# A change to a kernel

A Trainium2 kernel in raw Bass. Each change is traced through the code before it is run; then its result is given, and at the end why.

## The inputs

From the reference program:

~~~python
D_MODEL = 1024
BATCH = 1
SEQ = 512
DEPTH = 1
HG_HEADS = 8
HG_DK = 128
HG_DV = D_MODEL // HG_HEADS
HG_CHUNK = 64
RET_HEADS = 8
RET_DV = D_MODEL // RET_HEADS
RET_DK = RET_DV // 2
RET_CHUNK = 128
ROPE_BASE = 10000.0
EPS = 1e-6
HG_Q = HG_HEADS * HG_DK
HG_V = HG_HEADS * HG_DV
RET_Q = RET_HEADS * RET_DK
RET_V = RET_HEADS * RET_DV
SPLITS = [HG_Q, HG_Q, HG_V, HG_V, RET_Q, RET_Q, RET_V, RET_V, D_MODEL, D_MODEL]
D_IN = sum(SPLITS)
DEPTH_2 = 2
N_A_LAYERS = DEPTH_2 // 2
N_B_LAYERS = DEPTH_2 - N_A_LAYERS
CONV_WIDTH = 31
HEAD_DIM = 64
N_HEADS = D_MODEL // HEAD_DIM
N_KV_HEADS = N_HEADS // 4
GROUP = N_HEADS // N_KV_HEADS
WINDOW = 128
BLOCK = 128
N_BUCKETS = 32
MAX_DISTANCE = 128
D_FF = -(-8 * D_MODEL // (3 * 256)) * 256
NEG_INF = -1e30
_drawn_inputs = setup_inputs
def setup_inputs(seed=0):
    out = dict(first_inputs(seed))
    for name, value in second_inputs(seed + 1).items():
        if name != "x":
            out[name + "_2"] = value
    return out
def setup_inputs(seed=0):
    import zlib
    import numpy as np
    out = dict(_drawn_inputs(seed))
    spreads = {}
    factors = {'norm_g': 3.268,
     'b_ada': 3.12,
     'hg_lb_logits': 7.003,
     'hg_norm_g': 8.0,
     'ret_norm_g': 8.0,
     'conv_b_pw1_2': 3.627,
     'conv_ln_b_2': 3.868,
     'norm_kv_2': 4.274,
     'sinks_2': 8.0}
    for name, (base, spread) in spreads.items():
        noise = np.random.default_rng([zlib.crc32(name.encode()), seed]).standard_normal(out[name].shape)
        drawn = base * np.exp(spread * noise) if base else spread * noise
        out[name] = __import__('jax').numpy.asarray(drawn.astype(out[name].dtype))
    for name, factor in factors.items():
        out[name] = (out[name] * factor).astype(out[name].dtype)
    return out
~~~

## The kernel

This version passes the check below. Parts that the changes do not touch are left out, as marked.

~~~python
from contextlib import ExitStack
import numpy as np
import concourse.bass as bass
from concourse import mybir
F32 = mybir.dt.float32
F32R = mybir.dt.float32r
I32 = mybir.dt.int32
ACT = mybir.ActivationFunctionType
ALU = mybir.AluOpType
AX_X = mybir.AxisListType.X
P = 128
T = 512
# ... lines 13 to 26 left out
FF_PARTS = (8, 8, 6)
MIXED_PARTS = 2
def ff_order():
    order, starts = [], [sum(FF_PARTS[:part]) for part in range(len(FF_PARTS))]
    for part, n in enumerate(FF_PARTS):
# ... lines 32 to 35 left out
FF_ORDER, FF_STARTS = ff_order()
FF_PAIRS = len(FF_ORDER)
FF_MIXES = sum(FF_PARTS[:MIXED_PARTS]) // 2
HALF = KC // 2
TH = T // 2
PAIRED = tuple(c + h * HALF for c in range(HALF) for h in range(2))
# ... lines 42 to 62 left out
    done, bank, last, order, runs, n = {c: 0 for c in DVE_CHUNKS}, {}, {}, [], [], 0
# ... lines 64 to 85 left out
GROUP = P // FOLD
# ... lines 87 to 96 left out
    for layer in range(2):
# ... lines 98 to 121 left out
class Steps:
    def __init__(self, eng, sem):
        self.eng, self.sem = eng, sem
# ... lines 125 to 130 left out
    def mark(self, ins):
        ins.then_inc(self.sem, 1)
        self.local += 1
        return self.local
    def wait(self, local=None):
        v = self.base + (self.local if local is None else local)
        self.eng.wait_ge(self.sem, v if self.i is None else self.i * self.per + v)
    def done(self, ins):
        self.mark(ins)
        self.wait()
def program(nc, weights, ada_in, xT, x_turned, vec_in, sinks_in, rel_in, ret_tab, lvl_in, eye_in, tri_in, hot_in, ident_in, taps_in,
            rel_scratch, glu_scratch, outT):
    ctx = ExitStack()
    with ctx:
        def sb(name, shape, dt=F32, where=ctx):
            return where.enter_context(nc.sbuf_tensor(name, shape, dt))
        def sem(name):
            return ctx.enter_context(nc.semaphore(name))
# ... lines 149 to 154 left out
        xa_mix = sb("xa_mix", [P, 4, HALF, 2, TH], F32R, where=xa_mem)
# ... lines 156 to 172 left out
        sq = sb("sq", [P, 2, T])
        lnv = sb("lnv", [P, T])
        rstd = sb("rstd", [P, T])
        hbuf = sb("hbuf", [P, 4, T])
        sink = sb("sink", [P, AH])
        sink_neg = sb("sink_neg", [P, AH])
        first = ExitStack()
# ... lines 180 to 219 left out
        second = ExitStack()
# ... lines 221 to 226 left out
        res = sb("res", [P, KC, T], where=second)
# ... lines 228 to 268 left out
        gps = ctx.enter_context(nc.psum_tensor("gps", [P, SLOTS, T], F32))
        aps = ctx.enter_context(nc.psum_tensor("aps", [P, 4, T], F32))
# ... lines 271 to 276 left out
        evicted = [sem(f"evicted{j}") for j in range(SLOTS)]
# ... lines 278 to 292 left out
        made = sem("made")
# ... lines 294 to 373 left out
        mix_made = sem("mix_made")
        mix_high = sem("mix_high")
        mix_ready = sem("mix_ready")
        silu_ready = sem("silu_ready")
# ... lines 378 to 384 stand in the diff
        half_added = sem("half_added")
        y_ready = sem("y_ready")
        out_done = sem("out_done")
        def vcol(name, c=0):
# ... lines 389 to 409 left out
        products = [hbuf[:, 0, :], hbuf[:, 1, :], hbuf[:, 2, :], sq[:, 0, :], sq[:, 1, :]]
# ... lines 411 to 420 left out
        FIRST_SQUARES = [sq[:, 0, :], sq[:, 1, :]] + [hbuf[:, n, :] for n in range(4)]
        HALVES = (slice(0, TH), slice(TH, T))
        LAST_ROWS = [(c, HALVES[0]) for c in range(KC - 2)] + [(c, slice(0, T)) for c in range(KC - 2, KC)] + [(c, HALVES[1]) for c in range(KC - 2)]
        LAST_BANKS = (gps[:, 3, 0:TH], gps[:, 0, TH:])
        X_MIX, X_CONV_IN, X_PW2, X_KV, X_Q = range(5)
        UP_SUM, UP_ROW, GATE_ROW = ((aps[:, 2, 0:TH], gps[:, 2, 0:TH]), (aps[:, 3, 0:TH], gps[:, 3, 0:TH]), (gps[:, 0, :], gps[:, 1, :]))
        UP_ROWS = (aps[:, 2:4, 0:TH], gps[:, 2:4, 0:TH])
        NORM_BANK = gps[:, 1, :]
        MIX_BANKS, BLOCK_BANKS = aps[:, 0:2, :], aps[:, 2:4, :]
        MIX_T2, MIX_T3, MIX_T1, MIX_T4 = (MIX_BANKS[:, n // 2, n % 2 * TH:(n % 2 + 1) * TH] for n in range(4))
        SQUARES = [sq[:, 0, :], sq[:, 1, :]] + [squares[:, n, :] for n in range(5)] + [hbuf[:, 0, :]]
        def staged(f):
            return gps[:, 0:2, :] if f % FF_PAIRS == 0 else aps[:, 0:2, :]
        def block_bank(c):
            return hbuf[:, 2, :] if c == KC - 2 else BLOCK_BANKS[:, c % 2, :]
        def halves(ap):
            return ap.rearrange("p (a t) -> p a t", a=2)
        def blocks_of(w, s, sums=None):
            a, b = w[:, 2 * s, :], w[:, 2 * s + 1, :]
            made = {} if sums is None else {f"sum{n}": sums[:, s, at, :] for at, n in enumerate((1, 2, 4))}
            return {"w11": a[:, 0:T], "w12": a[:, T:], "diff": b[:, 0:T], "w22": b[:, T:], **made}
        hidden_mix = (xa_mix, xb_mix)
        def hid_single(m):
            at = 3 * 4 * TH if m == 0 else 4 * TH + (m - 1) * 2 * TH
            return (hid_bottom if m == 0 else hid_top)[:, at:at + 2 * TH].rearrange("p (h t) -> p h t", h=2)
        def hid_double(m):
            at = m * 4 * TH if m < 3 else 0
            return (hid_bottom if m < 3 else hid_top)[:, at:at + 4 * TH].rearrange("p (b h t) -> p b h t", b=2, h=2)
        def hid_mix(layer, m, h):
            return hidden_mix[layer][:, :, m, h, :].rearrange("p (a b) t -> p a b t", a=2)
# ... lines 451 to 456 stand in the diff
        U_KEYS = 7
        U_SC = (8, 9)
        U_STATE = 10
        U_AV = ((11, 12), (22, 23))
# ... lines 461 to 464 left out
        def _(sp):
# ... lines 466 to 481 left out
            with sp.Fori(1, START["pw2"]) as i:
# ... lines 483 to 502 left out
            def loads(first, last):
                with sp.Fori(first, last) as i:
# ... lines 505 to 512 left out
            def ffn(layer):
                f0, up, down = layer * FF_PAIRS, START[f"up{layer}"], START[f"down{layer}"]
# ... lines 515 to 527 left out
        def _(pool):
            TT = nc.gpsimd.tensor_tensor
            for j in range(SLOTS):
                pool.sem_inc(lo_ready[j], 1)
            def w_low(I, j):
                pool.wait_ge(hi_ready[j], I + 1)
                TT(w_lo[:, j, :], w_raw[:, j, :], w_hi[:, j, :].bitcast(F32), ALU.subtract).then_inc(lo_ready[j], 1)
            for j in range(3):
                w_low(0, j)
            with pool.Fori(0, PAIRS) as p:
                def head_low(e, r):
                    pool.wait_ge(osq_high, p * 4 + (2 * e + r + 1))
                    TT(osq_lo[:, r, :], hbuf[:, 2 + r, :], osq_hi[:, r, :].bitcast(F32), ALU.subtract).then_inc(osq_low, 1)
# ... lines 541 to 548 left out
            TT(lead_lo, mixed[:, 0, :], lead_hi.bitcast(F32), ALU.subtract).then_inc(lead_ready, 1)
            w_low(START["w_out"], 3)
            with pool.Fori(START["w_out"] + 1, START["pw1"]) as i:
# ... lines 552 to 555 left out
            def tap(i):
# ... lines 557 to 560 left out
                if c == SHARED_CHUNK and k == SHARED_AT:
                    pool.wait_ge(conv_done, TAPS_END.index(c) + 1)
# ... lines 563 to 577 left out
            total = hbuf[:, 3, :]
            pool.wait_ge(tap_added, TAPS - 1)
            pool.wait_ge(conv_done, TAPS_END.index(DVE_CHUNKS[0]) + 1)
# ... lines 581 to 584 left out
            pool.sem_inc(diff_low, 1)
            def lows(first, last):
                with pool.Fori(first, last) as i:
                    for j in range(SLOTS):
                        w_low(i, j)
            def pair_low(I, f, s):
                raw, hi, lo = blocks_of(w_raw, s), blocks_of(w_hi, s, sum_hi), blocks_of(w_lo, s, sum_lo)
                pool.wait_ge(hi_ready[2 * s], I + 1)
                TT(lo["w11"], raw["w11"], hi["w11"].bitcast(F32), ALU.subtract).then_inc(first_low, 1)
                pool.wait_ge(raw_in[2 * s + 1], I * 16 + 16)
                pool.wait_ge(diff_low, f + 1)
                TT(diff[:], raw["w11"], raw["diff"], ALU.subtract).then_inc(diff_made, 1)
                TT(lo["w12"], raw["w12"], hi["w12"].bitcast(F32), ALU.subtract).then_inc(lo_ready[2 * s], 1)
                pool.wait_ge(diff_high, f + 1)
                TT(lo["diff"], diff[:], hi["diff"].bitcast(F32), ALU.subtract).then_inc(diff_low, 1)
                pool.wait_ge(hi_ready[2 * s + 1], I + 1)
                TT(lo["w22"], raw["w22"], hi["w22"].bitcast(F32), ALU.subtract).then_inc(lo_ready[2 * s + 1], 1)
            def add_squares(n, first, last):
                for m in range(first, last):
                    pool.wait_ge(sq_ready, KC * n + m + 1)
# ... lines 605 to 610 stand in the diff
                add_squares(norm, 1, 5)
# ... lines 612 to 620 stand in the diff
            lows(START["kv"], START["up1"])
            ffn(1)
        @block.scalar
        def _(act):
            own = Steps(act, act_own)
            def w_high(I, j):
                act.wait_ge(raw_in[j], I * 16 + 16)
                act.wait_ge(tile_done[j], I + 1)
                nc.scalar.copy(w_hi[:, j, :], w_raw[:, j, :]).then_inc(hi_ready[j], 1)
# ... lines 630 to 637 left out
            def rms_square(n, c, src):
                if c >= 2:
                    act.wait_ge(sum_done, SUMS[n] - KC + c - 1)
                nc.scalar.activation(sq[:, c % 2, :], src, ACT.Square).then_inc(sq_ready, 1)
            def rms_finish(n, out=rstd, bank=aps[:, 0, :]):
# ... lines 643 to 645 left out
            def gain_high(dst, c, gain):
                nc.scalar.mul(dst[:, c, :], res[:, c, :], gain(c)).then_inc(xh_ready, 1)
# ... lines 648 to 660 left out
            act.wait_ge(made, 1)
# ... lines 662 to 664 left out
            for c in range(KC):
                bank = shift_banks[c % len(shift_banks)]
                act.wait_ge(shift_parts, c + 1)
                nc.scalar.copy(shift_rows[:, c % 2, :], bank[:, 0:P]).then_inc(shift_copied, 1)
                act.wait_ge(shift_full, c + 1)
                own.mark(nc.scalar.activation(mod[:, c:c + 1], bank[:, P:P + 1], ACT.Identity, bias=vcol("b_ada", c)))
                act.wait_ge(h_ready, c + 1)
                own.wait()
                nc.scalar.activation(xa_hi[:, c, :], hbuf[:, c % 4, :], ACT.Identity, bias=mod[:, c:c + 1]).then_inc(xh_ready, 1)
# ... lines 674 to 678 left out
            with act.Fori(0, PAIRS) as p:
# ... lines 680 to 687 left out
                def decays(e):
# ... lines 689 to 691 left out
                    nc.scalar.activation(hbuf[:, 1, :], cum[:, e, :], ACT.Exp).then_inc(decay_ready, 1)
                def keys_by_token(u, dst):
                    nc.scalar.copy(dst[:].rearrange("p n k -> p (n k)"), bank(u)[:, 0:3 * P]).then_inc(taken[u % 4], 1)
                def head_square(e, r):
                    nc.scalar.activation(hbuf[:, 2 + r, :], bank(U_AV[e][r]), ACT.Square).then_inc(osq_ready, 1)
                    act.wait_ge(osq_ready, p * 4 + (2 * e + r + 1))
                    nc.scalar.copy(osq_hi[:, r, :], hbuf[:, 2 + r, :]).then_inc(osq_high, 1)
# ... lines 699 to 714 left out
                for e in range(2):
                    nc.scalar.activation(sq[:, e, :], chunk(2 + e), ACT.Sigmoid).then_inc(q_sig, 1)
# ... lines 717 to 861 left out
            for c in range(KC):
                act.wait_ge(h_ready, KC + c + 1)
                nc.scalar.activation(xa_hi[:, c, :], hbuf[:, c % 4, :], ACT.Silu, bias=vcol("ln_b", c)).then_inc(xh_ready, 1)
                nc.scalar.activation(conv[:, c, :], hbuf[:, c % 4, :], ACT.Silu, bias=vcol("ln_b", c)).then_inc(silu_done, 1)
            raw, high = [blocks_of(w_raw, s) for s in range(2)], [blocks_of(w_hi, s, sum_hi) for s in range(2)]
            def first_row_high(I, s):
                act.wait_ge(raw_in[2 * s], I * 16 + 16)
                act.wait_ge(tile_done[2 * s], I + 1)
                nc.scalar.copy(w_hi[:, 2 * s, :], w_raw[:, 2 * s, :]).then_inc(hi_ready[2 * s], 1)
            def last_block_high(I, s):
                act.wait_ge(raw_in[2 * s + 1], I * 16 + 16)
                act.wait_ge(tile_done[2 * s + 1], I + 1)
                nc.scalar.copy(high[s]["w22"], raw[s]["w22"]).then_inc(hi_ready[2 * s + 1], 1)
            def sums_high(I, f, s):
                act.wait_ge(tile_done[2 * s + 1], I + 1)
                act.wait_ge(sum_made, 3 * f + 2)
                nc.scalar.copy(sum_hi[:, s, 0:2, :], staged(f)).then_inc(sum_high, 1)
            def last_sum_high(f, s):
                act.wait_ge(sum_made, 3 * f + 3)
                nc.scalar.copy(high[s]["sum4"], staged(f)[:, 0, :]).then_inc(sum_high, 1)
            def diff_to_high(I, f, s):
                act.wait_ge(diff_made, f + 1)
                act.wait_ge(tile_done[2 * s + 1], I + 1)
                nc.scalar.copy(high[s]["diff"], diff[:]).then_inc(diff_high, 1)
            def copied(f, step, dst, src):
                act.wait_ge(product_done, 4 * f + step)
                nc.scalar.copy(dst, src).then_inc(partial_copied, 1)
            def residual_mix(layer, phase, n, x_mix, first_ahead=0):
                gain = lambda c: vcol("norm_ffn", layer * KC + PAIRED[c])
                up, f0 = START[f"up{layer}"], layer * FF_PAIRS
                def scale(c):
# ... lines 893 to 898 left out
                    nc.scalar.mul(block_bank(c), res[:, PAIRED[c], :], gain(c)).then_inc(scaled, 1)
                def top_high(m):
                    nc.scalar.mul(x_blocks[:, 0, m, 0, :], res[:, PAIRED[2 * m], 0:TH], gain(2 * m)).then_inc(block_high, 1)
                def bottom_high(m):
                    nc.scalar.mul(x_blocks[:, 1:3, m, 0, :], halves(res[:, PAIRED[2 * m + 1], :]), gain(2 * m + 1)).then_inc(block_high, 1)
# ... lines 904 to 908 left out
                def mixes_high(m):
                    act.wait_ge(mix_made, HALF * layer + m + 1)
                    nc.scalar.copy(x_mix[:, :, m, 0, :], MIX_BANKS.rearrange("p a (b t) -> p (a b) t", t=TH)).then_inc(mix_high, 1)
                def square(c):
                    nc.scalar.activation(SQUARES[c], res[:, PAIRED[c], :], ACT.Square).then_inc(sq_ready, 1)
# ... lines 914 to 943 left out
                sums_high(up, f0, 0)
                last_block_high(up, 0)
                diff_to_high(up, f0, 0)
# ... lines 947 to 949 left out
                last_sum_high(f0, 0)
# ... lines 951 to 954 left out
                act.wait_ge(sum_low, 2 * f0 + 2)
                copied(f0, 1, GATE_ROW[0][:, 0:TH], UP_ROW[0])
                act.wait_ge(mix_made, HALF * layer + HALF)
                for n in range(2):
                    nc.scalar.copy(x_mix[:, 2 * n:2 * n + 2, HALF - 1, 0, :], halves(MIX_BANKS[:, n, :])).then_inc(mix_high, 1)
                square(7)
            residual_mix(0, "pw2", RMS_FF0, xb_mix, first_ahead=1)
            def ffn(layer, hidden, norm, n_next, gain=None, dst=None):
                f0, up, down = layer * FF_PAIRS, START[f"up{layer}"], START[f"down{layer}"]
# ... lines 964 to 981 stand in the diff
                    copied(f, 1, GATE_ROW[s][:, 0:TH], UP_ROW[s])
                for n in range(FF_PAIRS):
# ... lines 984 to 990 stand in the diff
                    else:
                        w_high(down, 0)
                    if kind == "up":
                        silu(up + (n - 1) // 2, 1 - s)
                    if n > 1:
                        first_copy(f, I, s)
# ... lines 997 to 1004 stand in the diff
                        sums_high(I1, f + 1, s1)
                    if more:
                        last_block_high(I1, s1)
                        diff_to_high(I1, f + 1, s1)
                    else:
                        w_high(down, 1)
                    copied(f, 4, GATE_ROW[s][:, TH:], UP_ROW[s])
                    if more:
                        last_sum_high(f + 1, s1)
                    if n == 0:
                        rms_finish(norm, bank=NORM_BANK)
# ... lines 1016 to 1028 stand in the diff
                    band = bass.AP(rel_scratch.tensor, P - 1, [[REACH, P], [P * (REACH + 1), AH], [1, BAND]])
                    act.dma_start(bias[:], band).then_inc(bias_in, 16)
                residual(f"down{layer}", n_next, gain, dst, chunks=KC - layer)
            ffn(0, xa_hi, RMS_FF0, RMS_ATTN, lambda c: vcol("norm_kv", c), xb_hi)
            I = START["kv"]
# ... lines 1034 to 1043 left out
            act.sem_inc(tile_done[2], 1)
            ahead(I, 3)
            for t in range(NT):
                ins = nc.scalar.mul(vtok[:, t, :], gps[:, 2 + t // 2, (t % 2) * 2 * P:(t % 2 + 1) * 2 * P], r_col[:, 1, t:t + 1])
                if t % 2:
                    ins.then_inc(evicted[2 + t // 2], 1)
            def probs_out(c):
                for e in range(2):
                    hh = 2 * c + e
                    act.wait_ge(pt_full, hh + 1)
                    nc.scalar.copy(pT[:, e, 0:4, :], aps[:, 2 * e, :].rearrange("p (n t) -> p n t", t=P))
                    nc.scalar.copy(pT[:, e, 4:7, :], aps[:, 2 * e + 1, 0:3 * P].rearrange("p (n t) -> p n t", t=P))\
                      .then_inc(pt_ready, 1)
            def attention_high(c):
                act.wait_ge(o_full, c + 1)
                nc.scalar.copy(xb_hi[:, c, :], gps[:, c % SLOTS, :]).then_inc(o_hi, 1)
# ... lines 1060 to 1082 left out
            for h, cols in enumerate(HALVES):
                act.wait_ge(half_added, h + 1)
                nc.scalar.activation(sq[:, 1, cols], res[:, KC - 1, cols], ACT.Square).then_inc(sq_ready, 1)
                act.wait_ge(sum_done, SUMS[RMS_LAST] + h)
                own.done(nc.scalar.activation(lnv[:, cols], aps[:, h, cols], ACT.Ln, bias=eps_col[:], scale=1.0 / D))
                nc.scalar.activation(rstd[:, cols], lnv[:, cols], ACT.Exp, scale=-0.5).then_inc(rstd_ready, 1)
        @block.vector
        def _(dve):
            own = Steps(dve, dve_own)
            TT, TS, STT = nc.vector.tensor_tensor, nc.vector.tensor_scalar, nc.vector.scalar_tensor_tensor
# ... lines 1093 to 1096 left out
            for j in range(SLOTS):
                dve.sem_inc(evicted[j], 1)
                dve.sem_inc(taken[j], 1)
            dve.sem_inc(gates_used, 1)
            dve.sem_inc(mixed_ready, 1)
            dve.sem_inc(rows_free, 2)
            def x_build(src, gain, hi, lo):
                dve.wait_ge(rstd_ready, RMS_LN + 1)
                def h(c):
                    STT(by_tile(hbuf[:, c % 4, :]), by_tile(src[:, c, :]), gain(c), rows_of, ALU.mult, ALU.mult).then_inc(h_ready, 1)
                for c in range(3):
                    h(c)
                for c in range(KC):
                    dve.wait_ge(silu_done, c + 1)
                    TT(lo[:, c, :], src[:, c, :], hi[:, c, :].bitcast(F32), ALU.subtract).then_inc(x_ready, 1)
                    if c + 3 < KC:
                        h(c + 3)
            def gain_low(b, c, gain, hi, lo):
                dve.wait_ge(xh_ready, KC * b + c + 1)
                STT(lo[:, c, :], res[:, c, :], gain(c), hi[:, c, :].bitcast(F32), ALU.mult, ALU.subtract).then_inc(x_ready, 1)
            own.done(nc.vector.memset(lnv[:, 0:P], 1.0))
            TT(ones_r[:], lnv[:, 0:P], lnv[:, 0:P], ALU.mult)
            nc.vector.memset(eps_col[:], EPS).then_inc(made, 1)
# ... lines 1120 to 1173 left out
            with dve.Fori(0, PAIRS) as p:
# ... lines 1175 to 1213 left out
                def carried(u, dst, order, decay=None):
                    b = bank(u)
                    own.done(nc.vector.tensor_copy(dst[:, 0, :], b[:, order[0] * P:(order[0] + 1) * P]))
                    for n in (1, 2):
                        more = b[:, order[n] * P:(order[n] + 1) * P]
                        if decay is None:
                            ins = TT(dst[:, n, :], more, dst[:, n - 1, :], ALU.add)
                        else:
                            ins = STT(dst[:, n, :], dst[:, n - 1, :], decay[n - 1], more, ALU.mult, ALU.add)
# ... lines 1223 to 1227 left out
                def near_levels(e):
                    u = U_LV[e]
                    for n, levels in enumerate(LEVEL_BANKS):
                        b = bank(u + n)
                        dve.sem_inc(passed, 1)
                        for m, level in enumerate(levels):
                            ins = nc.vector.copy_predicated(right(at_near[:], level), close(lvl_mask[:, level, :], level),
# ... lines 1235 to 1369 left out
            def residual(phase, n, scale=None, shift=None, build=None, double=False):
                def add_squares(m):
# ... lines 1372 to 1374 left out
                    ins = TT(lnv[:], sq[:, 0, :] if m == 1 else lnv[:], sq[:, m % 2, :], ALU.add)
                    if double:
                        total = hbuf[:, 2, :]
                        ins = TT(total, hbuf[:, 0, :] if m == 1 else total, hbuf[:, m % 2, :], ALU.add)
# ... lines 1379 to 1384 left out
                for c in range(KC):
# ... lines 1386 to 1392 left out
                    if scale is not None:
                        ins = STT(res[:, c, :], b, scale(c), res[:, c, :], ALU.mult, ALU.add)
                    elif shift is not None:
                        ins = STT(res[:, c, :], b, shift(c), res[:, c, :], ALU.add, ALU.add)
                    else:
                        ins = TT(res[:, c, :], b, res[:, c, :], ALU.add)
# ... lines 1399 to 1485 left out
            def residual_mix(layer, phase, n, x_mix, shift=None):
                up, f0 = START[f"up{layer}"], layer * FF_PAIRS
                gain = lambda c: vcol("norm_ffn", layer * KC + PAIRED[c])
                second = lambda c: res[:, PAIRED[c], TH:]
                first = lambda c: res[:, PAIRED[c], 0:TH]
                made = {}
                def evict(c):
                    I, j, chunk = START[phase] + c // SLOTS, c % SLOTS, PAIRED[c]
                    b = full(I, j)
                    if shift is not None:
                        ins = STT(res[:, chunk, :], b, shift(chunk), res[:, chunk, :], ALU.add, ALU.add)
                    else:
                        ins = TT(res[:, chunk, :], b, res[:, chunk, :], ALU.add)
                    ins.then_inc(evicted[j], 1)
                def evicted_before(c):
                    dve.wait_ge(evicted[c % SLOTS], START[phase] + c // SLOTS + 2)
                def top_low(m):
                    dve.wait_ge(block_high, KC * layer + 2 * m + 1)
                    TT(x_blocks[:, 0, m, 1, :], block_bank(2 * m)[:, 0:TH], x_blocks[:, 0, m, 0, :].bitcast(F32), ALU.subtract).then_inc(block_ready, 1)
                def bottom_low(m):
# ... lines 1506 to 1508 left out
                    if m < HALF - 1:
                        ins = TT(x_blocks[:, 1:3, m, 1, :], halves(block_bank(c)), high, ALU.subtract)
                    else:
                        ins = STT(x_blocks[:, 1:3, m, 1, :], halves(res[:, PAIRED[c], :]), gain(c), high, ALU.mult, ALU.subtract)
                    ins.then_inc(block_ready, 1)
# ... lines 1514 to 1520 left out
                def mix(m):
                    c = 2 * m + 1
                    evicted_before(c)
                    own.wait(made[m])
                    at = own.mark(STT(MIX_T2, second(c), gain(c), MIX_T1, ALU.mult, ALU.subtract))
                    STT(MIX_T3, second(c), gain(c), block_bank(c - 1)[:, TH:], ALU.mult, ALU.subtract)
                    own.wait(at)
                    STT(MIX_T4, first(c), gain(c), MIX_T2, ALU.mult, ALU.subtract).then_inc(mix_made, 1)
                def mix_low(m, first=0, last=HALF, step=1):
                    dve.wait_ge(mix_high, (HALF + 1) * layer + m + step)
                    mixes = MIX_BANKS.rearrange("p a (b t) -> p (a b) t", t=TH)[:, first:last]
                    TT(x_mix[:, first:last, m, 1, :], mixes, x_mix[:, first:last, m, 0, :].bitcast(F32), ALU.subtract).then_inc(mix_ready, 1)
# ... lines 1533 to 1554 left out
                two_sums(up, f0, 0)
                bottom_low(2)
                mix_low(2)
                sums_low(f0, 0)
                last_sum(f0, 0)
# ... lines 1560 to 1562 left out
                last_sum_low(f0, 0)
# ... lines 1564 to 1569 left out
                two_sums(up, f0 + 1, 1)
            residual_mix(0, "pw2", RMS_FF0, xb_mix, shift=lambda c: vcol("b_pw2", c))
            def ffn(layer, hidden_hi, hidden_lo, norm, n_next, build=None):
                f0, up, down = layer * FF_PAIRS, START[f"up{layer}"], START[f"down{layer}"]
                def rows_taken(s):
                    if s == 1:
                        for j in (2, 3):
                            dve.sem_inc(evicted[j], 1)
                def gate_and_up(n, part, k):
                    f, I, s = f0 + n, up + n // 2, n % 2
                    if n == 0:
                        dve.wait_ge(rstd_ready, norm + 1)
                    dve.wait_ge(tile_done[2 * s + 1], I + 2)
                    TT(sq[:, s, :], GATE_ROW[s], rstd[:], ALU.mult).then_inc(evicted[s], 1)
                    own.done(TT(UP_ROWS[s], UP_ROWS[s], halves(hbuf[:, 2 * s + 1, :]), ALU.add))
# ... lines 1585 to 1632 stand in the diff
                        down_added(n - 1, k)
                    if n == 0:
                        dve.wait_ge(sq_used, USED[norm] + KC - 2)
# ... lines 1636 to 1654 stand in the diff
                gain_low(X_Q, c, lambda c: vcol("norm_mix", KC + c), xa_hi, xa_lo)
            dve.wait_ge(rstd_ready, RMS_ATTN + 1)
            for j in range(2):
                TT(kT[:, j, :], full(START["kv"], j), rstd[:], ALU.mult).then_inc(evicted[j], 1)
            TS(sink_neg[:], sink[:], -1.0, None, ALU.mult)
            dve.wait_ge(bias_in, 16)
            def queries(c):
                STT(qT[:, c % 2, :], full(START["q"] + c // SLOTS, c % SLOTS), -HD ** -0.5, rstd[:], ALU.mult, ALU.mult)\
# ... lines 1663 to 1683 left out
            def attention_low(c):
                dve.wait_ge(o_hi, c + 1)
                TT(xb_lo[:, c, :], gps[:, c % SLOTS, :], xb_hi[:, c, :].bitcast(F32), ALU.subtract).then_inc(o_lo, 1)
# ... lines 1687 to 1700 left out
            for n, (c, cols) in enumerate(LAST_ROWS):
# ... lines 1702 to 1704 left out
                STT(y[:, c, cols], res[:, c, cols], vcol("norm_final", c), rstd[:, cols], ALU.mult, ALU.mult).then_inc(y_ready, 1)
# ... lines 1706 to 1708 left out
        def _(pe):
            mm = nc.tensor.matmul
            for j in range(SLOTS):
                pe.sem_inc(tile_done[j], 1)
# ... lines 1713 to 2006 left out
            def column_sums(out, src, first, last):
                for g in range(NT):
                    ins = mm(out[g * GROUP:(g + 1) * GROUP, 0:P], ones[:, 0:GROUP], src[:, g * P:(g + 1) * P], start=first, stop=last)
                return ins
            def to_rows(src):
                for g in range(NT):
                    rows = slice(g * GROUP, (g + 1) * GROUP)
                    ins = mm(aps[:, g, g * P:(g + 1) * P], fold[rows, :], src[rows, :], start=True, stop=True)
# ... lines 2015 to 2039 left out
            for c in TAPS_END:
                if c not in (DVE_CHUNKS[0], SHARED_CHUNK, PART_CHUNK):
                    pe.wait_ge(conv_done, TAPS_END.index(c) + 1)
# ... lines 2043 to 2049 left out
            for c in range(KC):
# ... lines 2051 to 2053 left out
                column_sums(gps[:, 0, :], sq[:, c % 2, :], c == 0, c == KC - 1).then_inc(sum_done, 1)
# ... lines 2055 to 2072 left out
            def seven_products(f, I, s, x, lead=None):
                def input_made(name, k):
                    if name == "w11":
                        pe.wait_ge(block_ready, KC * lead + 2 * k + 1)
                    elif name in ("w12", "sum4"):
# ... lines 2078 to 2090 left out
                pe.wait_ge(rows_free, f + 1)
# ... lines 2092 to 2111 left out
                product("w12", GATE_ROW[s][:, 0:TH]).then_inc(tile_done[2 * s], 1)
# ... lines 2113 to 2118 left out
                product("sum4", GATE_ROW[s][:, TH:]).then_inc(tile_done[2 * s + 1], 1)
            def ffn(layer_n, norm, x_mix, hidden):
                f0, up, down = layer_n * FF_PAIRS, START[f"up{layer_n}"], START[f"down{layer_n}"]
                x, own_x = normed_inputs(x_mix), hidden_inputs(layer_n)
                def quads(first, last):
                    with pe.Fori(first, last) as i:
                        for s in range(2):
                            seven_products(i * 2 + (f0 + s), i + up, s, x)
                seven_products(f0, up, 0, x, lead=layer_n)
                pe.wait_ge(evicted[1], up + 1)
                sum_running(norm, bank=NORM_BANK, last_square=SQUARES[KC - 1])
                seven_products(f0 + 1, up, 1, x)
                at = 1
                for part in range(MIXED_PARTS):
                    lead_down, last_down = (FF_ORDER.index(("down", part, m)) for m in (0, KC // 2 - 1))
# ... lines 2134 to 2147 stand in the diff
                for c in range(2, KC - layer_n):
                    dense(down + c // SLOTS, c % SLOTS, hidden, n)
            ffn(0, RMS_FF0, xb_mix, xa)
            I = START["kv"]
            for j in range(2):
# ... lines 2153 to 2240 left out
            def sum_last(h):
                pe.wait_ge(sq_ready, KC * RMS_LAST + KC + h)
                mm(aps[:, h, HALVES[h]], ones[:], sq[:, 1, HALVES[h]], start=False, stop=True).then_inc(sum_done, 1)
# ... lines 2244 to 2284 left out
    for layer in range(2):
# ... lines 2286 to 2290 left out
        for kind, part, k in FF_ORDER:
# ... lines 2292 to 2350 left out
def kernel(**inputs):
# ... lines 2352 to 2375 left out
    aps = {k: nc.dram_tensor(f"{k}_dram", v.shape, mybir.dt.from_np(v.dtype), kind="ExternalInput").ap()
# ... lines 2377 to 2383 left out
~~~

## The check

Each version is built for the chip and then run in the instruction-level simulator with its race detector on. The run must end, and the outputs must be finite and agree with the reference within bounds. A version can fail by a data race, a semaphore race, a deadlock, NaN or inf, wrong values, a read of memory that it has not written, or a refusal by the build. The simulator fills memory that was never written with NaN and refuses most reads of bytes that still belong to an earlier tile.

## Change 1, to the kernel above

~~~diff
--- before.py
+++ after.py
@@ -378,7 +378,8 @@
         rows_free = sem("rows_free")
         hid_high = sem("hid_high")
         hid_low = sem("hid_low")
-        hid_mixed = sem("hid_mixed")
+        row_ready = sem("row_ready")
+        row_copied = sem("row_copied")
         hid_mix_high = sem("hid_mix_high")
         hid_mix_low = sem("hid_mix_low")
         half_done = sem("half_done")
@@ -451,6 +452,8 @@
         hid_rows = hbuf[:, 0:4:2, :].rearrange("p a (b t) -> p a b t", b=2)
         def hidden_at(layer, part, k):
             return layer * FF_CHUNKS + FF_STARTS[part] + k
+        def mixed_at(layer, part, k):
+            return layer * 2 * FF_MIXES + FF_STARTS[part] + k
         def mixes_before(layer, part):
             return layer * FF_MIXES + FF_STARTS[part] // 2
         U_LV = (0, 15)
@@ -605,6 +608,9 @@
                     if m > 1:
                         pool.wait_ge(sq_used, USED[n] + m - 1)
                     TT(lnv[:], SQUARES[0] if m == 1 else lnv[:], SQUARES[m], ALU.add).then_inc(sq_used, 1)
+            def hidden_mix_low(layer, part, m):
+                pool.wait_ge(hid_mix_high, mixes_before(layer, part) + m + 1)
+                TT(hid_mix(layer, m, 1), hid_rows, hid_mix(layer, m, 0).bitcast(F32), ALU.subtract).then_inc(hid_mix_low, 1)
             def ffn(layer):
                 f0, up, down = layer * FF_PAIRS, START[f"up{layer}"], START[f"down{layer}"]
                 norm = RMS_FF1 if layer else RMS_FF0
@@ -612,9 +618,11 @@
                 pair_low(up, f0, 0)
                 add_squares(norm, 5, KC - 1)
                 pair_low(up, f0 + 1, 1)
-                with pool.Fori(1, FF_PAIRS // 2) as i:
-                    for s in range(2):
-                        pair_low(i + up, i * 2 + (f0 + s), s)
+                for n in range(2, FF_PAIRS):
+                    pair_low(up + n // 2, f0 + n, n % 2)
+                    kind, part, k = FF_ORDER[n - 2]
+                    if kind == "up" and part < MIXED_PARTS and k % 2 == 1:
+                        hidden_mix_low(layer, part, k // 2)
                 lows(down, down + KC // SLOTS)
             lows(START["pw2"] + 1, START["up0"])
             ffn(0)
@@ -964,18 +972,27 @@
                 def silu(I, s):
                     act.wait_ge(evicted[s], I + 2)
                     nc.scalar.activation(sq[:, s, :], sq[:, s, :], ACT.Silu).then_inc(silu_ready, 1)
-                def hidden_high(f, part, k):
-                    row = hbuf[:, 2 * (k % 2), :]
+                def row_copy(s, part, k):
+                    mixes = mixes_before(layer, part) + k // 2
+                    if mixes > 0:
+                        act.wait_ge(hid_mix_low, mixes)
+                    nc.scalar.copy(halves(hbuf[:, 0, :]), UP_ROWS[s]).then_inc(row_copied, 1)
+                def hidden_high(s, part, k):
+                    act.wait_ge(row_ready, hidden_at(layer, part, k) + 1)
+                    if part >= MIXED_PARTS:
+                        nc.scalar.copy(halves(hidden[:, k, :]), UP_ROWS[s]).then_inc(hid_high, 1)
+                    elif k % 2 == 1:
+                        nc.scalar.copy(hid_double(k // 2)[:, :, 0, :], UP_ROWS[s]).then_inc(hid_high, 1)
+                    elif part > 0 and k == 0:
+                        row_copy(s, part, k)
+                    else:
+                        row_copy(s, part, k)
+                        act.wait_ge(row_copied, mixes_before(layer, part) + k // 2 + 1)
+                        nc.scalar.copy(hid_single(k // 2)[:, 0, :], hbuf[:, 0, 0:TH]).then_inc(hid_high, 1)
+                def early_high():
+                    nc.scalar.copy(hid_single(0)[:, 0, :], hbuf[:, 0, 0:TH]).then_inc(hid_high, 1)
+                def hidden_mix_high(f, part, m):
                     act.wait_ge(rows_free, f + 3)
-                    if part >= MIXED_PARTS:
-                        ins = nc.scalar.copy(hidden[:, k, :], row)
-                    elif k % 2 == 0:
-                        ins = nc.scalar.copy(hid_single(k // 2)[:, 0, :], row[:, 0:TH])
-                    else:
-                        ins = nc.scalar.copy(hid_double(k // 2)[:, :, 0, :], halves(row))
-                    ins.then_inc(hid_high, 1)
-                def hidden_mix_high(part, m):
-                    act.wait_ge(hid_mixed, mixes_before(layer, part) + m + 1)
                     nc.scalar.copy(hid_mix(layer, m, 0), hid_rows).then_inc(hid_mix_high, 1)
                 def first_copy(f, I, s):
                     act.wait_ge(evicted[s], I + 1)
@@ -984,7 +1001,6 @@
                     f, I, s = f0 + n, up + n // 2, n % 2
                     I1, s1 = up + (n + 1) // 2, (n + 1) % 2
                     kind, part, k = FF_ORDER[n - 1] if n else (None, None, None)
-                    early = kind == "up" and k == 0 and part > 0
                     more = n + 1 < FF_PAIRS
                     if more:
                         first_row_high(I1, s1)
@@ -997,8 +1013,8 @@
                     if more and n > 0:
                         sums_high(I1, f + 1, s1)
                     copied(f, 2, hbuf[:, 2 * s + 1, TH:], UP_SUM[s])
-                    if kind == "up" and not early:
-                        hidden_high(f - 1, part, k)
+                    if kind == "up":
+                        hidden_high(1 - s, part, k)
                     copied(f, 3, hbuf[:, 2 * s + 1, 0:TH], UP_ROW[s])
                     if n == 0:
                         act.wait_ge(sq_used, USED[norm] + 4)
@@ -1016,13 +1032,14 @@
                         first_copy(f + 1, I1, s1)
                     if kind == "down" and k == KC // 2 - 1:
                         act.wait_ge(tile_done[2 * (1 - s) + 1], up + (n - 1) // 2 + 2)
-                        hidden_high(f0 + FF_ORDER.index(("up", part + 1, 0)), part + 1, 0)
+                        if part + 1 < MIXED_PARTS:
+                            early_high()
                     if kind == "up" and part < MIXED_PARTS and k % 2 == 1:
-                        hidden_mix_high(part, k // 2)
+                        hidden_mix_high(f - 1, part, k // 2)
                 kind, part, k = FF_ORDER[-1]
                 w_high(down, 2)
                 silu(I, s)
-                hidden_high(f, part, k)
+                hidden_high(s, part, k)
                 if layer == 0:
                     act.wait_ge(tile_done[3], down + 1)
                     act.wait_ge(rel_out, 16)
@@ -1585,48 +1602,57 @@
                     if part >= MIXED_PARTS:
                         own.done(TT(UP_ROWS[s], UP_ROWS[s], halves(rstd[:]), ALU.mult))
                     dve.wait_ge(silu_ready, hidden_at(layer, part, k) + 1)
-                    TT(halves(hbuf[:, 2 * s, :]), UP_ROWS[s], halves(sq[:, s, :]), ALU.mult).then_inc(rows_free, 1)
-                    rows_taken(s)
+                    TT(UP_ROWS[s], UP_ROWS[s], halves(sq[:, s, :]), ALU.mult).then_inc(row_ready, 1)
                 def down_added(n, m):
                     I, s = up + n // 2, n % 2
                     dve.wait_ge(tile_done[2 * s + 1], I + 2)
                     summed = own.mark(TT(UP_ROWS[s], UP_ROWS[s], halves(hbuf[:, 2 * s + 1, :]), ALU.add))
-                    first = own.mark(TT(sq[:, s, :], GATE_ROW[s], rstd[:], ALU.mult))
-                    dve.sem_inc(evicted[s], 1)
+                    first = own.mark(TT(GATE_ROW[s], GATE_ROW[s], rstd[:], ALU.mult))
                     own.wait(summed)
                     second = own.mark(TT(UP_ROWS[s], UP_ROWS[s], halves(rstd[:]), ALU.mult))
                     own.wait(first)
-                    TT(res[:, 2 * m, :], sq[:, s, :], res[:, 2 * m, :], ALU.add)
+                    TT(res[:, 2 * m, :], GATE_ROW[s], res[:, 2 * m, :], ALU.add).then_inc(evicted[s], 1)
                     own.wait(second)
                     TT(halves(res[:, 2 * m + 1, :]), UP_ROWS[s], halves(res[:, 2 * m + 1, :]), ALU.add).then_inc(rows_free, 1)
                     rows_taken(s)
                 made = {}
-                def hidden_low(part, k):
-                    even, odd = hbuf[:, 0, :], hbuf[:, 2, :]
-                    row, m = (even, odd)[k % 2], k // 2
-                    dve.wait_ge(hid_high, hidden_at(layer, part, k) + 1)
+                even, odd = hbuf[:, 0, :], hbuf[:, 2, :]
+                def high_at(part, k):
+                    return hidden_at(layer, part, k) + 1
+                def hidden_low(s, part, k):
+                    first, second = UP_ROWS[s][:, 0, :], UP_ROWS[s][:, 1, :]
                     if part >= MIXED_PARTS:
-                        TT(hidden_lo[:, k, :], row, hidden_hi[:, k, :].bitcast(F32), ALU.subtract).then_inc(hid_low, 1)
-                    elif k % 2 == 0:
-                        one = hid_single(m)
-                        TT(one[:, 1, :], row[:, 0:TH], one[:, 0, :].bitcast(F32), ALU.subtract).then_inc(hid_low, 1)
-                        dve.wait_ge(hid_low, hidden_at(layer, part, k) + 1)
-                        made["t1"] = own.mark(TT(even[:, 0:TH], even[:, TH:], even[:, 0:TH], ALU.subtract))
+                        dve.wait_ge(hid_high, high_at(part, k))
+                        TT(halves(hidden_lo[:, k, :]), UP_ROWS[s], halves(hidden_hi[:, k, :]).bitcast(F32), ALU.subtract).then_inc(rows_free, 1)
+                    elif k % 2 == 1:
+                        two = hid_double(k // 2)
+                        dve.wait_ge(hid_high, high_at(part, k))
+                        TT(two[:, :, 1, :], UP_ROWS[s], two[:, :, 0, :].bitcast(F32), ALU.subtract).then_inc(hid_low, 1)
+                        own.wait(made["t1"])
+                        third = own.mark(TT(odd[:, TH:], second, even[:, 0:TH], ALU.subtract))
+                        TT(even[:, TH:], second, even[:, TH:], ALU.subtract)
+                        own.wait(third)
+                        TT(odd[:, 0:TH], first, odd[:, TH:], ALU.subtract).then_inc(rows_free, 1)
+                    elif part > 0 and k == 0:
+                        dve.wait_ge(row_copied, mixes_before(layer, part) + 1)
+                        dve.sem_inc(rows_free, 1)
                     else:
-                        two = hid_double(m)
+                        one = hid_single(k // 2)
+                        dve.wait_ge(hid_high, high_at(part, k))
+                        TT(one[:, 1, :], first, one[:, 0, :].bitcast(F32), ALU.subtract).then_inc(hid_low, 1)
+                        made["t1"] = own.mark(TT(even[:, 0:TH], second, even[:, 0:TH], ALU.subtract))
                         own.wait(made["t1"])
-                        own.mark(TT(even[:, TH:], odd[:, TH:], even[:, TH:], ALU.subtract))
-                        TT(two[:, :, 1, :], halves(row), two[:, :, 0, :].bitcast(F32), ALU.subtract).then_inc(hid_low, 1)
-                        dve.wait_ge(hid_low, hidden_at(layer, part, k) + 1)
-                        own.done(TT(odd[:, TH:], odd[:, TH:], even[:, 0:TH], ALU.subtract))
-                        TT(odd[:, 0:TH], odd[:, 0:TH], odd[:, TH:], ALU.subtract).then_inc(hid_mixed, 1)
-                def hidden_mix_low(part, m):
-                    dve.wait_ge(hid_mix_high, mixes_before(layer, part) + m + 1)
-                    TT(hid_mix(layer, m, 1), hid_rows, hid_mix(layer, m, 0).bitcast(F32), ALU.subtract).then_inc(hid_mix_low, 1)
+                        dve.sem_inc(rows_free, 1)
+                    rows_taken(s)
+                def early_low(part):
+                    one = hid_single(0)
+                    dve.wait_ge(hid_high, high_at(part, 0))
+                    TT(one[:, 1, :], even[:, 0:TH], one[:, 0, :].bitcast(F32), ALU.subtract).then_inc(hid_low, 1)
+                    dve.wait_ge(hid_low, mixed_at(layer, part, 0) + 1)
+                    made["t1"] = own.mark(TT(even[:, 0:TH], even[:, TH:], even[:, 0:TH], ALU.subtract))
                 for n in range(FF_PAIRS):
                     f, s = f0 + n, n % 2
                     kind, part, k = FF_ORDER[n - 1] if n else (None, None, None)
-                    early = kind == "up" and k == 0 and part > 0
                     if kind == "up":
                         gate_and_up(n - 1, part, k)
                     if kind == "down":
@@ -1636,19 +1662,18 @@
                     if n + 1 < FF_PAIRS:
                         sums_low(f + 1, 1 - s)
                         last_sum(f + 1, 1 - s)
-                    if kind == "up" and not early:
-                        hidden_low(part, k)
+                    if kind == "up":
+                        hidden_low(1 - s, part, k)
                     if n + 1 < FF_PAIRS:
                         last_sum_low(f + 1, 1 - s)
                     if n + 2 < FF_PAIRS:
                         two_sums(up + (n + 2) // 2, f + 2, s)
                     if kind == "down" and k == KC // 2 - 1:
-                        hidden_low(part + 1, 0)
-                    if kind == "up" and part < MIXED_PARTS and k % 2 == 1:
-                        hidden_mix_low(part, k // 2)
+                        if part + 1 < MIXED_PARTS:
+                            early_low(part + 1)
                 kind, part, k = FF_ORDER[-1]
                 gate_and_up(FF_PAIRS - 1, part, k)
-                hidden_low(part, k)
+                hidden_low((FF_PAIRS - 1) % 2, part, k)
                 residual(f"down{layer}", n_next, build=build)
             ffn(0, xa_hi, xa_lo, RMS_FF0, RMS_ATTN, (X_KV, lambda c: vcol("norm_kv", c), xb_hi, xb_lo))
             for c in range(KC):
@@ -2134,14 +2159,14 @@
                     quads(at, lead_down // 2)
                     for n in range(lead_down // 2 * 2, last_down // 2 * 2 + 2):
                         if n == lead_down:
-                            pe.wait_ge(hid_low, hidden_at(layer_n, part + 1, 0))
+                            pe.wait_ge(hid_low, mixed_at(layer_n, part + 1, 0))
                             pe.wait_ge(hid_mix_low, mixes_before(layer_n, part + 1))
                         kind, _, _ = FF_ORDER[n]
                         seven_products(f0 + n, up + n // 2, n % 2, own_x if kind == "down" else x)
                     at = last_down // 2 + 1
                 quads(at, FF_PAIRS // 2)
                 n = FF_PARTS[-1]
-                ready_k = lambda k: pe.wait_ge(hid_low, hidden_at(layer_n, MIXED_PARTS, k) + 1)
+                ready_k = lambda k: pe.wait_ge(rows_free, f0 + FF_ORDER.index(("up", MIXED_PARTS, k)) + 3)
                 for k0, k1 in ((0, n - 1), (n - 1, n)):
                     for j in range(2):
                         dense(down, j, hidden, n, ready_k if j == 0 else None, part=(k0, k1))
~~~

### Trace

1. Hunks in order.
- Semaphores: `hid_mixed` goes; `row_ready` and `row_copied` arrive.
- `mixed_at(layer, part, k)` added: 2 * FF_MIXES = 16 counts per layer.
- Pool: `hidden_mix_low` moves here (reads `hid_rows` = `hbuf[:, 0]` and `hbuf[:, 2]`, writes `hid_mix(..., 1)`); the pair loop is unrolled.
- ACT: `row_copy`, `hidden_high`, `early_high`, `hidden_mix_high` are rewritten. `UP_ROWS[s]` in PSUM is the source of the copies into `hbuf[:, 0]`, `hid_double` and `hidden`; `hid_single` is copied from `hbuf[:, 0]`.
- ACT loop: `early` is gone; the call after the last down product is now `early_high()` only for `part + 1 < MIXED_PARTS`.
- DVE: `gate_and_up` multiplies in PSUM and increments `row_ready`; `down_added` works in place in `GATE_ROW[s]`; `hidden_low` releases `rows_free`; `early_low` is added.
- DVE loop: the same removal of `early`.
- PE: `hid_low` is waited at `mixed_at`; `ready_k` waits `rows_free`.

2. `hid_low` counts. Per layer, part 0 gives 8 (4 even, 4 odd). Part 1 gives 7 from `hidden_low` plus 1 from `early_low`. Part 2 gives none. That is 16, matching `mixed_at`. PE before part 0's downs waits for mixed_at(0, 1, 0) = 8, and before part 1's downs for 16. For layer 1, `early_low(1)` waits for 16 + 8 + 1 = 25, which is 16 + 8 + its own. These agree.

3. `hid_high` counts. Part 0 gives 8; part 1 gives 7 plus `early_high`; part 2 gives 6. That is 22 per layer, matching `hidden_at`. Part 1, k = 0 adds nothing until the early call. ACT reaches k = 1 later than that call if the deferral has its old meaning, so `high_at(1, 1)` = 10 is met by 8 + 1 + 1.

4. `rows_free`. DVE starts it at 2. Each down pair adds one and each up pair now adds one through `hidden_low`: a TT for part 2 and odd k, a `sem_inc` otherwise. After pair f it stands at f + 3. `hidden_mix_high(f - 1, ...)` waits for (f - 1) + 3, which the TT writing `odd[:, 0:TH]` supplies. `ready_k` waits for f0 + index + 3, supplied by the TT writing `hidden_lo[:, k]`. Counts close.

5. Does `dve.sem_inc(rows_free, 1)` on even k free the bank before its readers finish? The Trainium skill says a sequencer increment is no completion signal. Here `own.wait(made["t1"])` comes first. The preceding low subtraction is earlier on the strict FIFO VectorE queue, and the ACT copies are covered: the single-high copy follows the `row_copied` wait, and DVE waits for it by `hid_high`. For part 1, k = 0 DVE waits `row_copied`. With 8 mixes per layer, `mixes_before + k // 2 + 1` matches one row copy per even k. Closed.

6. Is `hbuf[:, 0]` overwritten while Pool still reads it? Mix m of part 0: Pool reads `hid_rows`, then increments `hid_mix_low`. The next `row_copy` waits for `hid_mix_low` at `mixes_before + k // 2`: for k = 2 that is 1, for part 1, k = 0 it is 4. `odd` is written only after the following `hid_high`, downstream of that copy. Closed.

7. Does the Pool placement make a cycle? For an odd up at order index j, Pool reaches `hidden_mix_low` at n = j + 2, after `pair_low` of j + 2. ACT supplies that pair's high parts at its n = j + 1, and its `hidden_mix_high` stands at the end of the same iteration. The following row copy is at ACT n = j + 2. Pool's pair j + 2 needs nothing from there. No cycle in the printed lines.

8. `down_added`: `GATE_ROW[s]` is multiplied in place, then added to `res` after `own.wait(first)`, with `evicted[s]` on that last reader. It has one tensor input from PSUM and one from SBUF. `UP_ROWS[s]` with `halves(sq)` is likewise one PSUM input. Pool's new operands are all SBUF. Operands are legal.

9. Part 2, k = 0. The old code treated every `kind == "up" and k == 0 and part > 0` as early, part 2 included. It wrote that row's hidden only after `act.wait_ge(tile_done[2 * (1 - s) + 1], up + (n - 1) // 2 + 2)`, when the last down of the preceding part had finished. So up(part + 1, 0) stands before the last down in FF_ORDER. Had it stood after, its silu would sit later on the same ACT queue than the copy that needed it.
The new `hidden_high` tests `if part >= MIXED_PARTS` first and does `nc.scalar.copy(halves(hidden[:, k, :]), UP_ROWS[s])` at once, in the iteration that follows up(2, 0). Its waits are `row_ready` and, before it, product 2 of the current pair. Neither covers the last down of part 1.

10. Do those bytes belong to anything that down reads? In layer 0 `hidden` is `xa_hi`, and the mixed hidden of part 1 is `hid_mix(0, m, h)`, a view of `xa_mix`, declared with `where=xa_mem`. The declaration of `xa_hi` is left out, so the space decides.
Per partition: `xa_mix` is 4*4*2*256*4 = 32 KiB, and `xb_mix` of the same use 32. `x_blocks` (3 blocks, 4, 2, 256) is 24. `w_raw`, `w_hi`, `w_lo` are 16 each, 48. `sum_hi` and `sum_lo` (2, 3, 512) are 24. `res` is 16, `hbuf` 8, `sq` 4, `lnv` and `rstd` 4. That is 192 KiB, before `squares`, `diff` and the hidden blocks of up to 14*TH and 10*TH floats (24 KiB).
The Trainium skill gives about 208 KiB usable. Another 32 KiB for separate `xa_hi` and `xa_lo` cannot fit, so they share bytes with a mix buffer; the names and `xa_mem` point at `xa_mix`.

11. With `xa_hi` at the start of that region, `xa_hi[:, 0, :]` is bytes 0 to 2047, which are `xa_mix[:, 0, 0, 0:2, :]`: the high and low of one mix for m = 0. With `xa_lo` 16 KiB on, `xa_lo[:, 0, :]` covers `xa_mix[:, 2, 0, :, :]`. Every down pair of part 1 contracts over m = 0 to 3 and so reads them, down(1, 3) included. ACT's copy and DVE's `rows_free` subtraction can both land before PE reads them.

12. Is there an indirect order? PE's down products wait on weights and on `rows_free` of two pairs back. DVE's `hidden_low` for up(2, 0) is what raises `rows_free` for that pair, so a later down actually waits for the overwrite. The last down therefore may read the new row in place of the mix, and an earlier down's reads are not ordered with it.
For part 1, k = 0 the row is parked in `hbuf[:, 0]` and `early_high` keeps the `tile_done` wait. Only part 2 lost it.

13. Weighing. Counts, PSUM release and the Pool move close. The open place is the removed deferral for part 2, k = 0: the write into `xa_hi[:, 0, :]` against PE's reads of `xa_mix` in part 1's down products. The aliasing rests on a space sum rather than a printed declaration. The numbers would be wrong too, but the race detector should meet the unordered write against PE reads first. The forecast is a data race.

Verdict before the run: it fails with a data race (chance of passing: 27 in 100).

### Result

The version read memory that it had not written, or went out of bounds.

~~~text
RuntimeError: Attempt to read data for sbuf tensor xa_mix (id: 11) accessed memory that's potentially conflicting with
  - xa_hi (line 146, 
~~~

## Trying a fix

Steps 9 to 11 found this fault. The message's refused read of `xa_mix` (id: 11), overlapping `xa_hi`, is part 1's down product after the early `hidden[:, 0, :]` copy; its text is cut after line 146. Parking part 2's first row in `hbuf[:, 0]` keeps its bank release.

~~~diff
--- before.py
+++ after.py
@@ -980,5 +980,5 @@
                 def hidden_high(s, part, k):
                     act.wait_ge(row_ready, hidden_at(layer, part, k) + 1)
-                    if part >= MIXED_PARTS:
+                    if part >= MIXED_PARTS and k > 0:
                         nc.scalar.copy(halves(hidden[:, k, :]), UP_ROWS[s]).then_inc(hid_high, 1)
                     elif k % 2 == 1:
@@ -988,5 +988,5 @@
                     else:
                         row_copy(s, part, k)
-                        act.wait_ge(row_copied, mixes_before(layer, part) + k // 2 + 1)
+                        act.wait_ge(row_copied, mixes_before(layer, part) + layer + k // 2 + 1)
                         nc.scalar.copy(hid_single(k // 2)[:, 0, :], hbuf[:, 0, 0:TH]).then_inc(hid_high, 1)
                 def early_high():
@@ -1035,4 +1035,6 @@
                         if part + 1 < MIXED_PARTS:
                             early_high()
+                        else:
+                            nc.scalar.copy(hidden[:, 0, :], hbuf[:, 0, :]).then_inc(hid_high, 1)
                     if kind == "up" and part < MIXED_PARTS and k % 2 == 1:
                         hidden_mix_high(f - 1, part, k // 2)
@@ -1622,5 +1624,5 @@
                 def hidden_low(s, part, k):
                     first, second = UP_ROWS[s][:, 0, :], UP_ROWS[s][:, 1, :]
-                    if part >= MIXED_PARTS:
+                    if part >= MIXED_PARTS and k > 0:
                         dve.wait_ge(hid_high, high_at(part, k))
                         TT(halves(hidden_lo[:, k, :]), UP_ROWS[s], halves(hidden_hi[:, k, :]).bitcast(F32), ALU.subtract).then_inc(rows_free, 1)
@@ -1635,5 +1637,5 @@
                         TT(odd[:, 0:TH], first, odd[:, TH:], ALU.subtract).then_inc(rows_free, 1)
                     elif part > 0 and k == 0:
-                        dve.wait_ge(row_copied, mixes_before(layer, part) + 1)
+                        dve.wait_ge(row_copied, mixes_before(layer, part) + layer + 1)
                         dve.sem_inc(rows_free, 1)
                     else:
@@ -1672,4 +1674,7 @@
                         if part + 1 < MIXED_PARTS:
                             early_low(part + 1)
+                        else:
+                            dve.wait_ge(hid_high, high_at(MIXED_PARTS, 0))
+                            TT(hidden_lo[:, 0, :], even, hidden_hi[:, 0, :].bitcast(F32), ALU.subtract)
                 kind, part, k = FF_ORDER[-1]
                 gate_and_up(FF_PAIRS - 1, part, k)
@@ -2167,5 +2172,5 @@
                 quads(at, FF_PAIRS // 2)
                 n = FF_PARTS[-1]
-                ready_k = lambda k: pe.wait_ge(rows_free, f0 + FF_ORDER.index(("up", MIXED_PARTS, k)) + 3)
+                ready_k = lambda k: pe.wait_ge(rows_free, f0 + FF_ORDER.index(("up", MIXED_PARTS, max(k, 1))) + 3)
                 for k0, k1 in ((0, n - 1), (n - 1, n)):
                     for j in range(2):
~~~

Both writes of `hidden` chunk 0 now follow the `tile_done` wait for part 1's last down. `row_copied` rises nine times per layer, hence `+ layer` in both waits. The untagged low subtraction precedes the k = 1 subtraction on VectorE, whose `rows_free` increment `ready_k(0)` now awaits. No memory is added. Another reader of `hbuf[:, 0]`, or a fault hidden behind the first, is the remaining risk; the closed counts make passing likely. Chance of passing: 82 in 100.

The patched version passed the check.

The run confirms that the read of `xa_mix` is no longer refused and that the new counts close; the patched version was not run on a chip. It cures the fault: both writes now follow the last down. It gives up the direct copy of row (2, 0) out of PSUM. That the refused reader was a part 1 down product was likely, not shown, since the order is left out. The `max(k, 1)` edit was not tested alone.

## Why change 1 failed

The rule that decides the case stands with the check: most reads of bytes that belong to another tile are refused, even where semaphores order them. Before the change, the high copy of every `up` row with `k == 0 and part > 0` was held back until ACT had passed `act.wait_ge(tile_done[2 * (1 - s) + 1], up + (n - 1) // 2 + 2)`. The change dropped that for part 2, so row (2, 0) went into `xa_hi` while `xa_mix` still had reads to come.

A chip would be harmed (not run): by the code, a down would multiply the new row in place of a mix.

The trace in hindsight. Steps 9 to 12 found the place; step 13 chose the wrong class. It ranked an unordered access first, although step 12 had said that "a later down actually waits for the overwrite".

The printed counts bear that out. PE waits `rows_free` at f + 1 and pair f leaves it at f + 3, so the products of pair f + 2 behind that wait start only after pair f's release. The lines just before the wait are left out; that no product stands there is inferred. For row (2, 0) that release follows `hid_high`, hence the write into `xa_hi`. Any part 1 down two or more pairs later is thus ordered behind the overwrite. For such a read there is no race to report, only bytes that now belong to `xa_hi`.

Step 12's "an earlier down's reads are not ordered with it" is too wide. The copy follows the wait for product 2 of the current pair, and TensorE finishes its matmuls in order, so every pair before that one has finished. Only later products of the pair right after row (2, 0) can stay unordered, and whether that pair is a down is not printed.

Step 13 assumed without checking that the race detector would speak first, and never weighed the ownership rule. The space sum in step 10 recounts to 192 KiB but does not prove the overlap: with the 24 KiB of hidden blocks it is already 216 KiB, above 208, though the kernel before the change was built and passed. The message confirms the overlap, and the patched version, which moves only this row's copy and low part behind the last down, passed.

To carry over. When a change drops a deferral before a write into memory that two tensors share, count whether the old tensor's remaining reads are ordered after the write. Most reads so ordered meet the checker's refusal of another tile's bytes, not its race report. Ordered or not, the write has to come after the last of those reads, or they can take the new bytes.
